# A change to a kernel

A Trainium2 kernel in raw Bass. Each change is traced through the code before it is run; then its result is given, and at the end why.

## The inputs

From the reference program:

~~~python
D_MODEL = 1024
BATCH = 1
SEQ = 1024
DEPTH = 1
N_MIXERS = 4
RMS_EPS = 1e-6
Q_BLOCK = 128
SSD_D_INNER = 2 * D_MODEL
SSD_HEAD_DIM = 64
SSD_HEADS = SSD_D_INNER // SSD_HEAD_DIM
SSD_GROUPS = 8
SSD_HEADS_PER_GROUP = SSD_HEADS // SSD_GROUPS
SSD_STATE = 128
SSD_CONV = 4
SSD_CHUNK = 128
SSD_CONV_DIM = SSD_D_INNER + 2 * SSD_GROUPS * SSD_STATE
SSD_IN_DIM = SSD_D_INNER + SSD_CONV_DIM + SSD_HEADS
SB_HEAD_DIM = 64
SB_HEADS = D_MODEL // SB_HEAD_DIM
LRU_WIDTH = 1408
LRU_BLOCKS = 16
LRU_BLOCK_DIM = LRU_WIDTH // LRU_BLOCKS
LRU_CONV = 4
LRU_C = 8.0
DIFF_HEAD_DIM = 64
DIFF_HEADS = D_MODEL // (2 * DIFF_HEAD_DIM)
ROPE_THETA = 10000.0
MOE_GROUPS = 4
MOE_EXPERTS_PER_GROUP = 8
MOE_EXPERTS = MOE_GROUPS * MOE_EXPERTS_PER_GROUP
MOE_TOP_K = 2
MOE_FF = 512
MOE_ROW_BLOCK = 128
kernel_name = 'hybrid_ssd_stickbreak_rglru_diffattn_hmoe'
~~~

The reference program's inputs, by name, type and shape:

~~~text
x: float32 [1, 1024, 1024]
positions: int32 [1, 1024]
norm_mix: float32 [1, 1024]
norm_ffn: float32 [1, 1024]
ssd_w_in: float32 [1, 1024, 6176]
ssd_conv_w: float32 [1, 4, 4096]
ssd_conv_b: float32 [1, 4096]
ssd_dt_bias: float32 [1, 32]
ssd_a_log: float32 [1, 32]
ssd_d: float32 [1, 32]
ssd_norm: float32 [1, 2048]
ssd_w_out: float32 [1, 2048, 1024]
sb_w_in: float32 [0, 1024, 3072]
sb_w_out: float32 [0, 1024, 1024]
lru_w_in: float32 [0, 1024, 2816]
lru_conv_w: float32 [0, 4, 1408]
lru_conv_b: float32 [0, 1408]
lru_w_rg: float32 [0, 16, 88, 88]
lru_b_rg: float32 [0, 16, 88]
lru_w_ig: float32 [0, 16, 88, 88]
lru_b_ig: float32 [0, 16, 88]
lru_lambda: float32 [0, 1408]
lru_w_out: float32 [0, 1408, 1024]
diff_w_in: float32 [0, 1024, 3072]
diff_q_norm: float32 [0, 64]
diff_k_norm: float32 [0, 64]
diff_lam_q1: float32 [0, 64]
diff_lam_k1: float32 [0, 64]
diff_lam_q2: float32 [0, 64]
diff_lam_k2: float32 [0, 64]
diff_sub_norm: float32 [0, 128]
diff_w_out: float32 [0, 1024, 1024]
moe_w_group: float32 [1, 1024, 4]
moe_b_group: float32 [1, 4]
moe_w_expert: float32 [1, 1024, 32]
moe_b_expert: float32 [1, 32]
moe_w_gate: float32 [1, 32, 1024, 512]
moe_w_up: float32 [1, 32, 1024, 512]
moe_w_down: float32 [1, 32, 512, 1024]
~~~

## The kernel

This version passes the check below. Parts that the changes do not touch are left out, as marked.

~~~python
from contextlib import ExitStack
import concourse.bass as bass
from concourse import mybir
ALU = mybir.AluOpType
ACT = mybir.ActivationFunctionType
AX = mybir.AxisListType
F32 = mybir.dt.float32
F32R = mybir.dt.float32r
I32 = mybir.dt.int32
U32 = mybir.dt.uint32
P = 128
EPS = 1e-6
HEAD_DIM = 64
GROUPS = 8
R = 4
STATE = 128
TAPS = 4
GCH = R * HEAD_DIM
TILES = 6
HALF = 512
UNITS = [(0, 0), (0, 1), (1, 0), (1, 1), (2, 0), (2, 1), (3, 0), (3, 1), (4, 0), (5, 0), (4, 1), (5, 1)]
NU = len(UNITS)
PLAN = {1: [11, NU + 0], 2: [NU + 1], 3: [NU + 2, NU + 3], 4: [NU + 4], 5: [NU + 5, NU + 6],
        6: [NU + 7], 7: [NU + 8, NU + 9], 8: [NU + 10]}
CYCLE = 16
# ... lines 26 to 35 left out
def bcast(ap, shape):
    return ap.to_broadcast(shape)
NPC = 12
class Weights:
    def __init__(self, nc, ctx, w_gate, w_up, w_down):
# ... lines 41 to 43 left out
        with ExitStack() as place:
            self.gu = [place.enter_context(nc.sbuf_tensor(f"w_gu{b}", self.shape, F32)) for b in range(2)]
        self.loaded = [[ctx.enter_context(nc.semaphore(f"w_loaded{b}_{j}")) for j in range(NPC)] for b in range(2)]
    def keep(self, nc, ctx):
        _, FF, D = self.src[2].shape
        for b in range(2):
            ctx.enter_context(nc.sbuf_tensor(f"place_gu{b}", self.shape, F32))
        self.d = [ctx.enter_context(nc.sbuf_tensor(f"w_d{b}", [P, FF // P, D], F32)) for b in range(2)]
    def load(self, sp, e, b, j):
        if j < 8:
            n = j // 2
            src = self.src[j % 2][bass.ds(e, 1)].rearrange("e (p k) f -> p (e k) f", p=P)[:, 2 * n:2 * n + 2, :]
            dst = self.gu[b][:, j % 2, 2 * n:2 * n + 2, :]
        else:
            n = j - 8
            src = self.src[2][bass.ds(e, 1)].rearrange("e (p k) d -> p (e k) d", p=P)[:, n:n + 1, :]
            dst = self.d[b][:, n:n + 1, :]
        sp.dma_start(dst, src).then_inc(self.loaded[b][j], 16)
# ... lines 62 to 64 left out
def mamba(nc, hacc, lg, weights, x, norm_w, w_in, conv_w, conv_b, dt_bias, a_log, d_skip, y_norm, w_out, acum_dram,
          norm2_w, w_group, w_expert, u2_dram):
    T, D = x.shape
    KD = D // P
    NT = T // P
    NH = GROUPS * R
    DIN = GROUPS * GCH
    XBC = DIN
    DTC = XBC + DIN + 2 * GROUPS * STATE
    CT = (DIN + 2 * GROUPS * STATE) // P
    LASTG = GROUPS - 1
    with ExitStack() as ctx:
        def sb(name, shape, dt=F32):
            return ctx.enter_context(nc.sbuf_tensor(name, shape, dt))
        def sem(name):
            return ctx.enter_context(nc.semaphore(name))
# ... lines 81 to 89 left out
        xbc = sb("xbc", [P, 2, 4, T])
        zs = sb("zs", [P, 2, T])
        E = sb("E", [P, 2, R, P])
        xdt = sb("xdt", [P, 2, GCH])
        xds = sb("xds", [P, 2, GCH])
# ... lines 95 to 101 stand in the diff
        yl = sb("yl", [P, 2, P], F32R)
        ms = sb("ms", [P, 2])
# ... lines 104 to 110 stand in the diff
        tri = sb("tri", [P, P])
        ones = sb("ones", [P, P])
        cw = sb("cw", [P, TAPS + 1, CT])
        dsk = sb("dsk", [P, 2 * GROUPS])
        nw = sb("nw", [P, 2 * GROUPS])
        alogb = sb("alogb", [P, NH])
        dtb = sb("dtb", [P, NH])
        ssq = sb("ssq", [P, NT])
        msx = sb("msx", [P, NT])
        rsx = sb("rsx", [P, NT])
        mhalf = sb("mhalf", [P, NT])
# ... lines 122 to 128 stand in the diff
        junk2 = raw[:].rearrange("p s n -> p (s n)")
        proj_ps = [ctx.enter_context(nc.psum_tensor(f"proj{j}", [P, 512], F32)) for j in range(2)]
        tcb_ps = [ctx.enter_context(nc.psum_tensor(f"tcb{j}", [P, 4, P], F32)) for j in range(2)]
        y_ps = ctx.enter_context(nc.psum_tensor("y_ps", [P, 2, GCH], F32))
        st_ps = ctx.enter_context(nc.psum_tensor("st_ps", [P, 2, GCH], F32))
        out_ps = [ctx.enter_context(nc.psum_tensor(f"out{j}", [P, 512], F32)) for j in range(2)]
# ... lines 135 to 157 left out
        cum_act = sem("cum_act")
# ... lines 159 to 169 left out
        unit_final = sem("unit_final")
        tcb_done = sem("tcb_done")
        btok_done = sem("btok_done")
# ... lines 173 to 186 stand in the diff
        ylo_done = sem("ylo_done")
        stat_mm = sem("stat_mm")
        ms_done = sem("ms_done")
# ... lines 190 to 199 left out
        u2T_done = sem("u2T_done")
        lg_mm = sem("lg_mm")
        lg_done = sem("lg_done")
# ... lines 203 to 208 stand in the diff
            return val(G, 1, 0)
        def wait(eng, s, G, per, add):
            if G[0] is None and G[1] * per + add <= 0:
                return
            eng.wait_ge(s, val(G, per, add))
        def pick(ap, G):
            return ap[:, bass.ds(gidx(G), 1)] if G[0] is not None else ap[:, G[1]:G[1] + 1]
        def unit_of(G, i):
            return (nxt(G), i - NU) if i >= NU else (G, i)
# ... lines 218 to 221 left out
        def steps(G):
            last = is_last(G)
            nolater = G[0] is None and G[1] >= LASTG - 1
            plan = {c: [i for i in PLAN[c] if not (last and i >= NU)] for c in PLAN}
# ... lines 226 to 230 left out
        def groups(eng, body):
            with eng.Fori(0, (GROUPS - 2) // 2) as i:
# ... lines 233 to 246 left out
        def _(sp):
# ... lines 248 to 250 left out
            def load_consts():
                sp.dma_start(dtb[:], dt_bias.partition_broadcast(P)).then_inc(consts_loaded, 16)
                sp.dma_start(alogb[:], a_log.partition_broadcast(P)).then_inc(consts_loaded, 16)
                sp.dma_start(dall, d_skip.partition_broadcast(P)).then_inc(consts_loaded, 16)
                sp.dma_start(rows[:, 0, :], conv_w.rearrange("k (n p) -> (k n) p", p=P)).then_inc(consts_loaded, 16)
                sp.dma_start(rows[0:CT, 1, :], conv_b.rearrange("(n p) -> n p", p=P)).then_inc(consts_loaded, 16)
                sp.dma_start(rows[CT:CT + 2 * GROUPS, 1, :], y_norm.rearrange("(n p) -> n p", p=P)
# ... lines 258 to 262 left out
            def column(G, t):
                if t < 2:
                    return val(G, GCH, XBC + t * P)
                if t < 4:
                    return val(G, STATE, XBC + DIN + (t - 2) * GROUPS * STATE)
                return val(G, GCH, (t - 4) * P)
# ... lines 269 to 271 left out
            def load_piece(G, what, place):
                piece_wait(sp, w_ready, G, place, -1)
                if what == "wo":
                    j = place - (0 if is_last(G) else 2)
                    row = val(G, GCH, (j // 2) * P)
# ... lines 277 to 280 left out
            def load_e(G, c):
                wait(sp, y_mm, G, NT, c - 1)
                src = acum_dram[bass.ds(val(G, NT * R, c * R), R), :].rearrange("r l -> (r l)").partition_broadcast(P)
                sp.dma_start(E[:, c % 2].rearrange("p r l -> p (r l)"), src).then_inc(e_loaded[c % 2], 16)
# ... lines 285 to 287 left out
            sp.dma_start(wdt.rearrange("p (k n) -> p k n", k=KD),
                         w_in[:, DTC + NH - P:DTC + NH].rearrange("(k p) n -> p k n", p=P)).then_inc(wdt_loaded, 16)
# ... lines 290 to 295 left out
            G0 = (None, 0)
            for j in range(2):
                sp.wait_ge(acT_sb, j + 1)
                sp.dma_start(acum_dram[j * P:(j + 1) * P, :], acs[:, j, :]).then_inc(acT_stored, 16)
# ... lines 300 to 305 left out
            def body(G):
                plan, early, late = steps(G)
                last = is_last(G)
                for c in range(1, 9):
# ... lines 310 to 313 left out
                    if last and c == 1:
                        wait(sp, gate_steps, G, 24, 1)
# ... lines 316 to 322 left out
            def load_first_experts(c):
                if c == 2:
                    wait(sp, proj_done, (None, LASTG), NU, NU)
# ... lines 326 to 337 left out
        def _(pool):
            nc.gpsimd.memset(ident[:], 0.0).then_inc(const_steps, 1)
# ... lines 340 to 342 left out
            nc.gpsimd.memset(S[:], 0.0).then_inc(const_steps, 1)
            nc.gpsimd.memset(xr[:], 0.0).then_inc(const_steps, 1)
            pool.wait_ge(const_steps, 6)
            nc.gpsimd.affine_select(out=ident[:], in_=ident[:], compare_op=ALU.not_equal, fill=1.0, base=0,
# ... lines 347 to 349 left out
            def low(dst, src, hi):
                return nc.gpsimd.tensor_tensor(dst, src, hi.bitcast(F32), ALU.subtract)
            def tile_low(t, half, slot):
                s = (t % 2, slice(half * 4, half * 4 + 4))
# ... lines 354 to 366 left out
            def piece(G, what, place):
# ... lines 368 to 371 left out
                        woh[:, j // 2, (j % 2) * 512:(j % 2) * 512 + 512]).then_inc(w_ready, 1)
                else:
# ... lines 374 to 379 stand in the diff
                for c in range(1, 9):
                    for what, place in early[c]:
                        piece(G, what, place)
                    k = c - 1
# ... lines 384 to 389 stand in the diff
            def root_h(k):
                if k is not None:
# ... lines 392 to 396 left out
        def _(act):
# ... lines 398 to 401 left out
            def free_slot(G, t):
                wait(act, proj_done, G, NU, (-1, 0, 2, 4, 6, 8)[t])
# ... lines 404 to 427 left out
            def copy_unit(G, i):
# ... lines 429 to 435 left out
                wait(act, proj_done, G, NU, i + 1)
                nc.scalar.activation(xr[:, half, 3:3 + HALF], proj_ps[i % 2][:], ACT.Copy).then_inc(raw_copied, 1)
            def tanh_unit(G, i, par):
                t, half = UNITS[i]
                cols = slice(half * HALF, half * HALF + HALF)
                if t < 4:
                    wait(act, conv_steps, G, 32, 4 * (i + 1))
                    nc.scalar.activation(xbc[:, par, t, cols], v[:], ACT.Tanh).then_inc(tanh_done, 1)
                else:
                    wait(act, proj_done, G, NU, i + 1)
                    if half == 0:
# ... lines 447 to 459 stand in the diff
                nc.scalar.activation(sq[:], ygf[:], ACT.Square).then_inc(sq_done, 1)
                for t in range(2):
                    nc.scalar.activation(yh[:, t, :], ygf[:, t, :], ACT.Copy, scale=nw[:, bass.ds(val(G, 2, t), 1)]
                                         ).then_inc(yhi_done, 1)
            def piece(G, what, place):
# ... lines 465 to 470 left out
                else:
                    H = nxt(G, 2) if place >= CYCLE else nxt(G)
                    free_slot(H, what)
                    tile_high(what, place % 2)
            def step_sizes():
                act.wait_ge(dt_steps, 3)
                nc.scalar.activation(tmp[2], tmp[2], ACT.Exp, scale=-1.0).then_inc(dt_act, 1)
                act.wait_ge(consts_loaded, 16 * 6)
                nc.scalar.activation(alogb[:], alogb[:], ACT.Exp).then_inc(dt_act, 1)
                act.wait_ge(dt_steps, 4)
                nc.scalar.activation(tmp[4], tmp[3], ACT.Ln).then_inc(dt_act, 1)
            def decays():
# ... lines 483 to 489 stand in the diff
                for j in range(2):
                    act.wait_ge(acT_mm, 2)
                    nc.scalar.activation(acs[:, j, :], st_ps[:, 0, j * P:(j + 1) * P], ACT.Copy).then_inc(acT_sb, 1)
                act.wait_ge(dt_steps, 15)
                nc.scalar.activation(dst[:].rearrange(flat), tmp[1], ACT.Exp).then_inc(cum_act, 1)
            G0 = (None, 0)
# ... lines 496 to 502 stand in the diff
                    for j in range(2):
                        act.wait_ge(dt_mm, j + 1)
# ... lines 505 to 514 left out
                tanh_unit(G0, i, 0)
                if half == 0 and t < 4:
                    act.wait_ge(proj_done, 2 * t + 2)
                    for q in (0, 1):
# ... lines 519 to 527 stand in the diff
                act.wait_ge(raw_loaded[place], 16 * (FIRST_PIECES // 2 + 1))
                act.wait_ge(proj_done, 11)
                tile_high(0, place)
            def body(G):
# ... lines 532 to 534 left out
                for c in range(1, 9):
# ... lines 536 to 539 left out
                    gated(G, k)
                    square_h(router_tile(last, c, 2))
# ... lines 542 to 548 stand in the diff
                    if c == 1:
                        for q in early[c][:2]:
# ... lines 551 to 585 left out
        def _(dve):
# ... lines 587 to 590 left out
            def channel_consts():
                dve.wait_ge(rows_T, 1)
                tT = y_ps[:].rearrange("p a n -> p (a n)")
# ... lines 594 to 596 left out
                vec.tensor_scalar(nw[:], tT[:, P + CT:P + CT + 2 * GROUPS], 0.5, None, ALU.mult).then_inc(halved, 1)
                dve.wait_ge(consts_loaded, 16 * 6)
                dh = dall.rearrange("p (n q) -> p n q", q=2)
                for q in range(2):
                    half_p = slice(q * HEAD_DIM, (q + 1) * HEAD_DIM)
# ... lines 602 to 614 left out
            for i in range(NT):
# ... lines 616 to 619 left out
                if i == NT // 2:
                    dve.wait_ge(wd_hi, 1)
                    vec.tensor_tensor(wl[:, 1], wdt.rearrange("p (k n) -> p k n", k=KD), wh[:, 1].bitcast(F32), ALU.subtract
                                      ).then_inc(wd_lo, 1)
                for j in range(2):
                    dve.wait_ge(uhi_done, 2 * i + j + 1)
                    cols = slice(i * P, (i + 1) * P)
                    vec.tensor_tensor(uTl[:, 4 * j:4 * j + 4, cols], tcb_ps[j][:],
                                      uTh[:, 4 * j:4 * j + 4, cols].bitcast(F32), ALU.subtract).then_inc(ulo_done, 1)
# ... lines 629 to 634 left out
            def gcr(ap):
                return ap.rearrange("p (g c r) -> p g c r", g=GROUPS, c=NT)
            def step_sizes():
                dve.wait_ge(dtT_mm, 2)
                b4 = dtb[:].rearrange("p (g r) -> p g r", g=GROUPS)
                for c in range(NT):
                    ins = vec.tensor_tensor(gcr(tmp[0])[:, :, c], tcb_ps[c // 4][:, c % 4, P - NH:P].rearrange("p (g r) -> p g r", g=GROUPS),
# ... lines 642 to 663 left out
                a4 = alogb[:].rearrange("p (g r) -> p g r", g=GROUPS)
                for g in range(GROUPS):
                    ins = vec.tensor_tensor(gcr(tmp[7])[:, g], dtT[:, g], a4[:, g:g + 1, :].to_broadcast([P, NT, R]), ALU.mult)
                    if g < GROUPS - 1:
                        ins.then_inc(halved, 1)
# ... lines 669 to 675 stand in the diff
                wait(dve, raw_copied, G, 8, i + 1)
                prev = i - 1 if i else -5
                wait(dve, unit_final, G, NU, prev + 1)
                n = 4 * i
                tile = (G, 2, t) if t < 2 else (G, 1, 2 * GROUPS + (t - 2) * GROUPS)
# ... lines 681 to 688 left out
            def final_unit(G, i, par):
                t, half = UNITS[i]
                cols = slice(half * HALF, half * HALF + HALF)
                wait(dve, tanh_done, G, NU, i + 1)
                if t < 4:
                    dst, src = xbc[:, par, t, cols], v[:]
# ... lines 695 to 754 stand in the diff
                    vec.scalar_tensor_tensor(yl[:, t, :], ygf[:, t, :], nw[:, bass.ds(val(G, 2, t), 1)],
                                             yh[:, t, :].bitcast(F32), ALU.mult, ALU.subtract).then_inc(ylo_done, 1)
            def mean_square(G, k):
                wait(dve, stat_mm, G, NT, k + 1)
                vec.tensor_scalar(ms[:, k % 2:k % 2 + 1], out_ps[0][:, 0:1], 1.0 / (4 * GCH), EPS, ALU.mult, ALU.add
# ... lines 760 to 766 left out
                                         ).then_inc(h_steps, 1)
            G0 = (None, 0)
# ... lines 769 to 776 stand in the diff
                if i == 2:
# ... lines 778 to 786 stand in the diff
                plan, early, late = steps(G)
                last = is_last(G)
                prev_b = None
                for c in range(1, 9):
                    k = c - 1
                    more = c < NT - 1 or not last
# ... lines 793 to 800 stand in the diff
                    mean_square_h(router_tile(last, c, 2))
                    if more:
# ... lines 803 to 809 stand in the diff
                    if A and A[1] < 8:
                        conv_unit(*A)
# ... lines 812 to 838 left out
        def _(pe):
# ... lines 840 to 844 left out
            def turn_rows():
                pe.wait_ge(consts_loaded, 16 * 6)
                nr = CT + 2 * GROUPS
                tT = y_ps[:].rearrange("p a n -> p (a n)")
                nc.tensor.transpose(tT[:, 0:P], rows[:, 0, :], ident[:])
                nc.tensor.transpose(tT[:, P:P + nr], rows[0:nr, 1, :], ident[0:nr, 0:nr]).then_inc(rows_T, 1)
            def unit(G, i, ks=range(KD)):
# ... lines 852 to 854 left out
                else:
                    wait(pe, w_ready, nxt(G, -1), CYCLE, FIRST_PIECES + TILE_PLACE[t] + 2)
                if i in (0, 1):
                    wait(pe, unit_final, G, NU, i - 1)
                elif i < 10:
                    wait(pe, raw_copied, G, 8, i - 1)
                else:
                    wait(pe, unit_final, G, NU, i - 1)
                cols = slice(half * HALF, half * HALF + HALF)
                for k in ks:
                    mm = mm3(proj_ps[i % 2][:], wh[:, t % 2, k, :], wl[:, t % 2, k, :],
                             uTh[:, k, cols], uTl[:, k, cols], k == 0, k == KD - 1)
                if ks[-1] == KD - 1:
                    mm.then_inc(proj_done, 1)
            def tcb(G, c):
                H, cc = (G, c) if c < 8 else (nxt(G), c - 8)
# ... lines 871 to 903 stand in the diff
                    mm = nc.tensor.matmul(out_ps[0][:, 0:1], sq[:, t, :], ones[:, 0:1], start=(t == 0), stop=(t == 1))
                mm.then_inc(stat_mm, 1)
            def project_out(G, k):
# ... lines 907 to 909 left out
                for j in (1, 0):
                    if j == 0:
                        wait(pe, ms_done, G, NT, k + 1)
                    for t in range(2):
                        cols = slice(j * 512, (j + 1) * 512)
                        mm = mm3(out_ps[j][:], yh[:, t, :], yl[:, t, :], woh[:, t, cols], wol[:, t, cols],
                                 t == 0, t == 1)
                    mm.then_inc(out_mm, 1)
            G0 = (None, 0)
            def steps_dt(j, ks):
                if ks[0] == 0:
                    pe.wait_ge(wd_lo, 1)
                for k in ks:
                    mm = mm3(out_ps[j][:], wh[:, 1, k, :], wl[:, 1, k, :], uTh[:, k, j * HALF:(j + 1) * HALF],
                             uTl[:, k, j * HALF:(j + 1) * HALF], k == 0, k == KD - 1)
                if ks[-1] == KD - 1:
                    mm.then_inc(dt_mm, 1)
            for i in range(NT):
                pe.wait_ge(xn_done, i + 1)
                for j in range(2):
                    if i >= 1:
                        pe.wait_ge(ulo_done, 2 * (i - 1) + j + 1)
                    for k in range(4):
                        col = (4 * j + k) * P
                        mm = nc.tensor.transpose(tcb_ps[j][:, k, :], xn[:, i % 2, col:col + P], ident[:])
                    mm.then_inc(xT_done, 1)
                if i >= NT // 2:
                    unit(G0, 0, range(2 * i - NT, 2 * i - NT + 2))
# ... lines 938 to 943 left out
            for c in range(NT):
                pe.wait_ge(dtc_done, c // 4 + 1)
                mm = nc.tensor.transpose(tcb_ps[c // 4][:, c % 4, :], dtc[:, c * P:(c + 1) * P], ident[:])
                if c % 4 == 3:
                    mm.then_inc(dtT_mm, 1)
            unit(G0, 1)
            unit(G0, 2)
            pe.wait_ge(dt_steps, 14)
            nc.tensor.matmul(y_ps[:, 0, :], tri[:], tmp[7], start=True, stop=True).then_inc(cum_mm, 1)
            nc.tensor.matmul(y_ps[:, 1, :], ones[:], tmp[7], start=True, stop=True).then_inc(cum_mm, 1)
            unit(G0, 3)
            pe.wait_ge(cum_act, 1)
            af = acum[:].rearrange("p g c r -> p (g c r)")
            for j in range(2):
                nc.tensor.transpose(st_ps[:, 0, j * P:(j + 1) * P], af[:, j * P:(j + 1) * P], ident[:]).then_inc(acT_mm, 1)
            for i in range(4, 10):
                unit(G0, i)
            tcb(G0, 0)
            unit(G0, 10)
# ... lines 963 to 969 stand in the diff
                for c in range(1, 9):
                    if plan[c]:
                        unit(*unit_of(G, plan[c][0]))
# ... lines 973 to 981 stand in the diff
                    turn_h(router_tile(last, c, 3), 1)
# ... lines 983 to 990 stand in the diff
                    return
                pe.wait_ge(u2_done, k + 1)
                wait(pe, unit_final, (None, LASTG), NU, NU)
                if k or j:
                    pe.wait_ge(u2T_done, 2 * k + j)
                for q in range(4):
                    col = (4 * j + q) * P
                    mm = nc.tensor.transpose(proj_ps[0][:, q * P:(q + 1) * P], u2[:, k % 2, col:col + P], ident[:])
                mm.then_inc(u2T_mm, 1)
            def logits(k):
# ... lines 1001 to 1004 left out
                for q in range(KD):
                    mm = nc.tensor.matmul(proj_ps[1][:, k * NL:(k + 1) * NL], u2T[:, q, :], wr[:, q, :],
                                          start=(q == 0), stop=(q == KD - 1))
                mm.then_inc(lg_mm, 1)
# ... lines 1009 to 1014 left out
def routing(nc, lg, ridx, etab, npairs, wtok, weights, xg, zero, ident, b_group, b_expert):
    NT = lg.shape[1]
    NL = EG + NE
    NTH = NT * P // P - 1
    with ExitStack() as ctx:
        def sb(name, shape, dt=F32):
            return ctx.enter_context(nc.sbuf_tensor(name, shape, dt))
        def sem(name):
            return ctx.enter_context(nc.semaphore(name))
        def psum(name, shape):
            return ctx.enter_context(nc.psum_tensor(name, shape, F32))
# ... lines 1026 to 1075 left out
        def _(pool):
# ... lines 1077 to 1091 left out
            g.memset(ident[:], 0.0).then_inc(const_steps, 1)
# ... lines 1093 to 1098 left out
        def _(act):
            act.wait_ge(steps, 7)
            nc.scalar.activation(g2[:], g1[:], ACT.Exp).then_inc(act_exp, 1)
            act.wait_ge(steps, 24)
            nc.scalar.activation(s8[:, 7, :], s8[:, 6, :], ACT.Exp).then_inc(act_exp, 1)
        @block.tensor
        def _(pe):
            pe.wait_ge(const_steps, 11)
            pe.wait_ge(steps, 29 + NT)
            flat = "p i e -> p (i e)"
# ... lines 1109 to 1118 left out
        def _(dve):
# ... lines 1120 to 1208 left out
            for q in range(4):
                n = slice(q * 4, q * 4 + 4)
                vec.tensor_tensor(hot[:, n], iota_p[:].unsqueeze(1).to_broadcast([P, 4, P]),
                                  place[:, n].unsqueeze(2).to_broadcast([P, 4, P]), ALU.is_equal).then_inc(hot_done, 1)
# ... lines 1213 to 1231 left out
def experts(nc, hacc, ridx, etab, npairs, wtok, weights, xg, zero, ident, u2_dram, y_dram, out):
    _, D, FF = weights.src[0].shape
    KD = D // P
    KF = FF // P
    NT = hacc.shape[1]
    T = NT * P
    RING = 4
    with ExitStack() as ctx:
        def sb(name, shape, dt=F32):
            return ctx.enter_context(nc.sbuf_tensor(name, shape, dt))
        def sem(name):
            return ctx.enter_context(nc.semaphore(name))
        def psum(name, shape):
            return ctx.enter_context(nc.psum_tensor(name, shape, F32))
# ... lines 1246 to 1261 left out
        y_ps = [psum(f"y3_{j}", [P, 512]) for j in range(2)]
# ... lines 1263 to 1279 left out
        y_mm = sem("y_mm3")
# ... lines 1281 to 1291 left out
        def wait(eng, s, p, b, per, add):
            if p[0] is None and val(p, b, per, add) <= 0:
                return
            eng.wait_ge(s, val(p, b, per, add))
# ... lines 1296 to 1307 left out
        def _(sp):
# ... lines 1309 to 1318 left out
            def load_down(p, b):
                e = sp.value_load(etab[0:1, bass.ds(val(p, b, 1, 0), 1)], min_val=0, max_val=NE - 1)
                for k in range(KF):
                    if k < KF - 1:
                        wait(sp, d_used, p, b, 3, k + 1 - 6)
                    else:
                        wait(sp, y_mm, p, b, 2, -2)
# ... lines 1326 to 1406 left out
        def _(pe):
            def turn_x(p, b, ahead):
# ... lines 1409 to 1412 left out
                for j in range(2):
                    for k in range(4):
                        mm = nc.tensor.transpose(tp[j][:, k, :], xk[:, 4 * j + k, :], ident[:])
                    mm.then_inc(turned, 1)
            def gate_up(p, b):
                wait(pe, xT_lo, p, b, 2, 2)
                wait(pe, hid_done, p, b, 1, 0)
                for j in range(8):
                    ps = (g_ps, u_ps)[j % 2]
                    wait(pe, w_lo, p, b, 8, j + 1)
                    for i in range(2):
# ... lines 1424 to 1427 left out
                        mm = nc.tensor.matmul(ps[:], xTh[:, b, k, :], wh[:, j % RING, f], start=False, stop=(k == KD - 1))
                    mm.then_inc(w_used, 1)
            def turn_hid(p, b):
# ... lines 1431 to 1433 left out
                for k in range(KF):
                    mm = nc.tensor.transpose(hT_ps[:, k, :], hk[:, k, :], ident[:])
                mm.then_inc(hT_mm, 1)
            def down(p, b):
                wait(pe, hT_done, p, b, 1, 1)
                for k in range(KF):
                    pe.wait_ge(weights.loaded[b][8 + k], val(p, 0, 8, 16))
                    for j in range(2):
                        if k == 0:
                            wait(pe, y_done, p, b, 2, j - 1)
                        mm = nc.tensor.matmul(y_ps[j][:], hT[:, b, k, :], weights.d[b][:, k, j * 512:(j + 1) * 512],
                                              start=(k == 0), stop=(k == KF - 1))
                        if k == KF - 1:
                            mm.then_inc(y_mm, 1)
                    if k < KF - 1:
                        mm.then_inc(d_used, 1)
# ... lines 1450 to 1462 left out
        def _(dve):
            vec = nc.vector
            def turn_x(p, b, ahead):
                par = (b + ahead) % 2
                for j in range(2):
                    wait(dve, xT_hi, p, b, 2, 2 * ahead + j + 1)
                    vec.tensor_tensor(xTl[:, par, 4 * j:4 * j + 4, :], tp[j][:], xTh[:, par, 4 * j:4 * j + 4, :].bitcast(F32),
                                      ALU.subtract).then_inc(xT_lo, 1)
# ... lines 1471 to 1474 left out
            def y_out(p, b):
                wait(dve, scattered[b], p, 0, 8, 0)
                for j in range(2):
                    wait(dve, y_mm, p, b, 2, j + 1)
                    vec.tensor_copy(yb[:, b, j * 512:(j + 1) * 512], y_ps[j][:]).then_inc(y_done, 1)
            def body(p, last):
                for b in range(2):
# ... lines 1482 to 1495 left out
                    wait(dve, y_mm, p, b, 2, -2)
# ... lines 1497 to 1508 left out
def layer(nc, x, norm_mix, norm_ffn, ssd_w_in, ssd_conv_w, ssd_conv_b, ssd_dt_bias, ssd_a_log, ssd_d, ssd_norm,
          ssd_w_out, moe_w_group, moe_b_group, moe_w_expert, moe_b_expert, moe_w_gate, moe_w_up, moe_w_down, out):
    T, D = x.shape[1:]
    with ExitStack() as ctx:
# ... lines 1513 to 1527 left out
        ident = ctx.enter_context(nc.sbuf_tensor("ident2", [P, P], F32))
# ... lines 1529 to 1551 left out
~~~

## The check

Each version is built for the chip and then run in the instruction-level simulator with its race detector on. The run must end, and the outputs must be finite and agree with the reference within bounds. A version can fail by a data race, a semaphore race, a deadlock, NaN or inf, wrong values, a read of memory that it has not written, or a refusal by the build. The simulator fills memory that was never written with NaN and refuses most reads of bytes that still belong to an earlier tile.

## Change 1, to the kernel above

~~~diff
--- before.py
+++ after.py
@@ -95,7 +95,6 @@
         btok = sb("btok", [P, 2, P])
         cbm = sb("cbm", [P, P])
         S = sb("S", [P, 2, GCH])
-        ysb = sb("ysb", [P, GCH])
         ygf = sb("ygf", [P, 2, P])
         sq = sb("sq", [P, 2, P])
         yh = sb("yh", [P, 2, P], F32R)
@@ -104,7 +103,7 @@
         rstd = sb("rstd", [P, 2])
         dtT = sb("dtT", [P, GROUPS, NT, R])
         acum = sb("acum", [P, GROUPS, NT, R])
-        eac = sb("eac", [P, GROUPS, NT, R])
+        EE = sb("EE", [P, 2, R, P])
         dst = sb("dst", [P, GROUPS, NT, R])
         dch = sb("dch", [P, GROUPS, NT, R])
         ident = sb("ident", [P, P])
@@ -122,7 +121,7 @@
         junk, xn, wb = xbc[:, 1, 0, :], xbc[:, 1, 1:3, :], xbc[:, 1, 3, :]
         wdt, dtc = xbc[:, 0, 0, :], xbc[:, 0, 1, :]
         tmp = [zs[:, j // 4, 256 * (j % 4):256 * (j % 4) + 256] for j in range(8)]
-        acs, rows, dall = sq, ygf, ysb[:, 0:NH]
+        acs, rows, dall = sq, ygf, EE[:, 0, 0, 0:NH]
         NL = EG + NE
         u2, u2T, wb2 = xbc[:, 0, 0:2, :], xbc[:, 0, 2, :].rearrange("p (k l) -> p k l", k=KD), xbc[:, 0, 3, :]
         wr = xr[:, 0, 0:KD * NL].rearrange("p (k n) -> p k n", k=KD)
@@ -173,14 +172,14 @@
         xdt_steps = sem("xdt_steps")
         cbm_done = sem("cbm_done")
         e_loaded = [sem(f"e_loaded{j}") for j in range(2)]
-        sub_steps = sem("sub_steps")
+        relu_done = sem("relu_done")
+        ce_done = sem("ce_done")
         exp_done = sem("exp_done")
         m_done = sem("m_done")
         y_mm = sem("y_mm")
         st_mm = sem("st_mm")
-        y_steps = sem("y_steps")
         s_steps = sem("s_steps")
-        yT_done = sem("yT_done")
+        ee_done = sem("ee_done")
         gate_steps = sem("gate_steps")
         sq_done = sem("sq_done")
         yhi_done = sem("yhi_done")
@@ -203,6 +202,8 @@
         def val(G, per, add):
             reg, off = G
             return off * per + add if reg is None else reg * (2 * per) + (off * per + add)
+        def states(n):
+            return n if n < NT else n - 1
         def nxt(G, n=1):
             return (G[0], G[1] + n)
         def gidx(G):
@@ -374,6 +375,15 @@
                     tile_low(what, place % 2, place % 2)
             for place in (0, 1):
                 piece((None, 0), 0, place)
+            def decayed_c(G, c):
+                if c % NT == 0:
+                    return
+                H, cc = (G, c) if c < 8 else (nxt(G), c - 8)
+                wait(pool, unit_final, H, NU, 7 if cc < 4 else 8)
+                wait(pool, ee_done, G, NT - 1, c if c < NT else c - 1)
+                rows_c = xbc[:, H[1] % 2, 3, cc * P:cc * P + P].unsqueeze(1).to_broadcast([P, R, P])
+                nc.gpsimd.tensor_tensor(EE[:, c % 2], EE[:, c % 2], rows_c, ALU.mult).then_inc(ce_done, 1)
+            decayed_c((None, 0), 1)
             def body(G):
                 plan, early, late = steps(G)
                 last = is_last(G)
@@ -384,6 +394,8 @@
                     wait(pool, ms_done, G, NT, k + 1)
                     nc.gpsimd.tensor_tensor(rstd[:, k % 2:k % 2 + 1], ms[:, k % 2:k % 2 + 1], mhalf[:, 0:1], ALU.pow
                                             ).then_inc(rstd_done, 1)
+                    if c < NT - 1 or not last:
+                        decayed_c(G, c + 1)
                     for what, place in late[c]:
                         piece(G, what, place)
                     root_h(router_tile(last, c, 2))
@@ -447,13 +459,27 @@
                         wait(act, gate_steps, G, 24, -12)
                     nc.scalar.activation(zs[:, t - 4, cols], proj_ps[i % 2][:], ACT.Tanh, scale=0.5
                                          ).then_inc(tanh_done, 1)
-            def exp_e(G, c):
-                wait(act, sub_steps, G, 32, 4 * c + 4)
+            def decay_rows(G, c):
+                wait(act, e_loaded[c % 2], G, 16 * NT // 2, 16 * (c // 2 + 1))
                 e = E[:, c % 2].rearrange("p r l -> p (r l)")
-                nc.scalar.activation(e, e, ACT.Exp).then_inc(exp_done, 1)
+                if c % NT:
+                    wait(act, y_mm, G, NT, c - 1)
+                    nc.scalar.activation(EE[:, c % 2].rearrange("p r l -> p (r l)"), e, ACT.Exp).then_inc(ee_done, 1)
+            def decay_between(G, c):
+                a = pick(acum, G) if c < 8 else pick(acum, nxt(G))
+                if c % NT:
+                    wait(act, ee_done, G, NT - 1, c if c < NT else c - 1)
+                for r in range(R):
+                    er = E[:, c % 2, r, :]
+                    nc.scalar.activation(er, er, ACT.Relu, bias=a[:, 0, c % 8, r:r + 1], scale=-1.0).then_inc(relu_done, 1)
+                wait(act, relu_done, G, 32, 4 * c + 4)
+                e = E[:, c % 2].rearrange("p r l -> p (r l)")
+                nc.scalar.activation(e, e, ACT.Exp, scale=-1.0).then_inc(exp_done, 1)
             def copy_b(G, c):
+                if c == NT - 1:
+                    return
                 wait(act, tcb_done, G, NT, c + 1)
-                wait(act, st_mm, G, NT, c - 1)
+                wait(act, st_mm, G, NT - 1, states(c - 1))
                 nc.scalar.activation(btok[:, c % 2, :], tcb_ps[c % 2][:, 2, :], ACT.Copy).then_inc(btok_done, 1)
             def gated(G, k):
                 wait(act, gate_steps, G, 24, 3 * k + 3)
@@ -483,7 +509,6 @@
                 flat = "p g c r -> p (g c r)"
                 act.wait_ge(cum_mm, 2)
                 nc.scalar.activation(acum[:].rearrange(flat), y_ps[:, 0, :], ACT.Copy).then_inc(cum_act, 1)
-                nc.scalar.activation(eac[:].rearrange(flat), y_ps[:, 0, :], ACT.Exp).then_inc(cum_act, 1)
                 nc.scalar.activation(dch[:].rearrange(flat), y_ps[:, 1, :], ACT.Exp).then_inc(cum_act, 1)
             def row_sums():
                 flat = "p g c r -> p (g c r)"
@@ -496,7 +521,7 @@
             for i in range(10):
                 t, half = UNITS[i]
                 if i == 8:
-                    act.wait_ge(cum_act, 4)
+                    act.wait_ge(cum_act, 3)
                 if t < 4:
                     copy_unit(G0, i)
                 if i == 0:
@@ -519,9 +544,11 @@
                         act.wait_ge(raw_loaded[q], 16 * (t + 3))
                         tile_high(t + 2, q)
                 if i == 6:
-                    exp_e(G0, 0)
+                    decay_rows(G0, 0)
+                    decay_between(G0, 0)
             copy_b(G0, 0)
-            exp_e(G0, 1)
+            decay_rows(G0, 1)
+            decay_between(G0, 1)
             copy_b(G0, 1)
             tanh_unit(G0, 10, 0)
             for place in (0, 1):
@@ -542,7 +569,8 @@
                     if prev_b is not None:
                         tanh_unit(*prev_b, (G[1] + 1) % 2)
                     if c < NT - 1 or not last:
-                        exp_e(G, c + 1)
+                        decay_rows(G, c + 1)
+                        decay_between(G, c + 1)
                     A = unit_of(G, plan[c][0]) if plan[c] else None
                     if A and A[1] < 8:
                         copy_unit(*A)
@@ -669,7 +697,7 @@
                 dve.wait_ge(halved, 5 + NT - 1 + GROUPS - 1)
                 link(ins)
             def decay_to_end():
-                dve.wait_ge(cum_act, 3)
+                dve.wait_ge(cum_act, 2)
                 link(vec.tensor_tensor(tmp[1], y_ps[:, 1, :], acum[:].rearrange("p g c r -> p (g c r)"), ALU.subtract))
             def conv_unit(G, i):
                 t, half = UNITS[i]
@@ -695,60 +723,58 @@
                 else:
                     dst, src = zs[:, t - 4, cols], proj_ps[i % 2][:]
                 vec.scalar_tensor_tensor(dst, dst, 1.0, src, ALU.add, ALU.mult).then_inc(unit_final, 1)
-            def sub_e(G, c):
-                wait(dve, e_loaded[c % 2], G, 16 * NT // 2, 16 * (c // 2 + 1))
-                a = pick(acum, G) if c < 8 else pick(acum, nxt(G))
-                for r in range(R):
-                    e = E[:, c % 2, r, :]
-                    vec.tensor_scalar(e, e, a[:, 0, c % 8, r:r + 1], 0.0, ALU.subtract, ALU.min).then_inc(sub_steps, 1)
             def spread(tab, G, c):
                 H = G if c < 8 else nxt(G)
                 return pick(tab, H)[:, 0, c % 8, :].unsqueeze(2).to_broadcast([P, R, HEAD_DIM])
             def heads(ap):
                 return ap.rearrange("p (r q) -> p r q", r=R)
             def prep(G, c):
-                wait(dve, btok_done, G, NT, c + 1)
+                if c == NT - 1:
+                    wait(dve, tcb_done, G, NT, c + 1)
+                else:
+                    wait(dve, btok_done, G, NT - 1, states(c) + 1)
                 wait(dve, y_mm, G, NT, c - 1)
                 tp = tcb_ps[c % 2]
                 vec.tensor_tensor(heads(xdt[:, c % 2, :]), heads(tp[:, 0:2, :].rearrange("p t q -> p (t q)")),
                                   spread(dtT, G, c), ALU.mult).then_inc(xdt_steps, 1)
                 wait(dve, m_done, G, NT, c)
                 vec.tensor_tensor(cbm[:], tp[:, 3, :], tri[:], ALU.mult).then_inc(cbm_done, 1)
-                wait(dve, xdt_steps, G, 2 * NT, 2 * c + 1)
-                wait(dve, st_mm, G, NT, c - 1)
-                vec.tensor_tensor(heads(xds[:, c % 2, :]), heads(xdt[:, c % 2, :]), spread(dst, G, c), ALU.mult
-                                  ).then_inc(xdt_steps, 1)
+                if c == NT - 1:
+                    return
+                wait(dve, xdt_steps, G, 2 * NT - 1, c + 1 + states(c))
+                wait(dve, st_mm, G, NT - 1, states(c - 1))
+                vec.scalar_tensor_tensor(heads(xds[:, c % 2, :]), heads(xdt[:, c % 2, :]), 1.0, spread(dst, G, c),
+                                         ALU.mult, ALU.mult).then_inc(xdt_steps, 1)
             def make_m(G, c):
                 wait(dve, exp_done, G, NT, c + 1)
                 wait(dve, cbm_done, G, NT, c + 1)
                 cb = cbm[:].unsqueeze(1).to_broadcast([P, R, P])
-                vec.tensor_tensor(E[:, c % 2], E[:, c % 2], cb, ALU.mult).then_inc(m_done, 1)
-            def y_and_state(G, c, last_chunk):
-                wait(dve, y_mm, G, NT, c + 1)
-                wait(dve, yT_done, G, NT, c)
-                vec.tensor_tensor(heads(ysb[:]), heads(y_ps[:, 0, :]), spread(eac, G, c), ALU.mult).then_inc(y_steps, 1)
-                wait(dve, y_steps, G, 2 * NT, 2 * c + 1)
-                vec.tensor_tensor(ysb[:], ysb[:], y_ps[:, 1, :], ALU.add).then_inc(y_steps, 1)
-                new = S[:, (c + 1) % 2, :]
-                wait(dve, st_mm, G, NT, c + 1)
-                if last_chunk:
+                vec.scalar_tensor_tensor(E[:, c % 2], E[:, c % 2], 1.0, cb, ALU.mult, ALU.mult).then_inc(m_done, 1)
+            def state(G, c):
+                if c == NT - 1:
+                    return
+                new, update = S[:, (c + 1) % 2, :], st_ps[:, c % 2, :]
+                wait(dve, st_mm, G, NT - 1, states(c) + 1)
+                wait(dve, y_mm, G, NT, c)
+                if c % NT == 0:
                     for j in range(2):
-                        vec.memset(new[:, j * P:(j + 1) * P], 0.0).then_inc(s_steps, 1)
+                        vec.tensor_copy(new[:, j * P:(j + 1) * P], update[:, j * P:(j + 1) * P]).then_inc(s_steps, 1)
                     return
-                wait(dve, s_steps, G, 2 * NT, 2 * c)
-                vec.tensor_tensor(heads(new), heads(S[:, c % 2, :]), spread(dch, G, c), ALU.mult).then_inc(s_steps, 1)
-                wait(dve, s_steps, G, 2 * NT, 2 * c + 1)
-                vec.tensor_tensor(new, new, st_ps[:, 0, :], ALU.add).then_inc(s_steps, 1)
+                wait(dve, s_steps, G, 2 * (NT - 1), 2 * c)
+                vec.scalar_tensor_tensor(heads(new), heads(S[:, c % 2, :]), 1.0, spread(dch, G, c), ALU.mult, ALU.mult
+                                         ).then_inc(s_steps, 1)
+                wait(dve, s_steps, G, 2 * (NT - 1), 2 * c + 1)
+                vec.tensor_tensor(new, new, update, ALU.add).then_inc(s_steps, 1)
             def gate(G, k):
                 par = G[1] % 2
                 cols = slice(k * P, k * P + P)
-                wait(dve, yT_done, G, NT, k + 1)
+                wait(dve, y_mm, G, NT, k + 1)
                 for t in range(2):
                     vec.scalar_tensor_tensor(ygf[:, t, :], xbc[:, par, t, cols], dsk[:, bass.ds(val(G, 2, t), 1)],
-                                             st_ps[:, 1, t * P:(t + 1) * P], ALU.mult, ALU.add).then_inc(gate_steps, 1)
+                                             y_ps[:, 0, t * P:(t + 1) * P], ALU.mult, ALU.add).then_inc(gate_steps, 1)
                 wait(dve, gate_steps, G, 24, 3 * k + 2)
                 wait(dve, unit_final, G, NU, 10 if k < 4 else 12)
-                vec.tensor_tensor(ygf[:], ygf[:], zs[:, :, cols], ALU.mult).then_inc(gate_steps, 1)
+                vec.scalar_tensor_tensor(ygf[:], ygf[:], 1.0, zs[:, :, cols], ALU.mult, ALU.mult).then_inc(gate_steps, 1)
             def gated_low(G, k):
                 wait(dve, yhi_done, G, 2 * NT, 2 * k + 2)
                 for t in range(2):
@@ -769,8 +795,6 @@
             for i in range(10):
                 if UNITS[i][0] < 4:
                     conv_unit(G0, i)
-                if i == 6:
-                    sub_e(G0, 0)
                 final_unit(G0, i, 0)
                 if i == 0:
                     step_sizes()
@@ -778,9 +802,8 @@
                     decay_to_end()
             prep(G0, 0)
             make_m(G0, 0)
-            sub_e(G0, 1)
             prep(G0, 1)
-            y_and_state(G0, 0, False)
+            state(G0, 0)
             make_m(G0, 1)
             final_unit(G0, 10, 0)
             def body(G):
@@ -793,8 +816,6 @@
                     gate(G, k)
                     if prev_b is not None and prev_b[1] < 8:
                         conv_unit(*prev_b)
-                    if more:
-                        sub_e(G, c + 1)
                     gated_low(G, k)
                     if prev_b is not None:
                         final_unit(*prev_b, (G[1] + 1) % 2)
@@ -803,7 +824,7 @@
                         prep(G, c + 1)
                     mean_square(G, k)
                     if c < NT or not last:
-                        y_and_state(G, c, c == NT - 1)
+                        state(G, c)
                     if more:
                         make_m(G, c + 1)
                     A = unit_of(G, plan[c][0]) if plan[c] else None
@@ -871,33 +892,38 @@
                 par = H[1] % 2
                 cols = slice(cc * P, cc * P + P)
                 wait(pe, unit_final, H, NU, 7 if cc < 4 else 8)
-                wait(pe, xdt_steps, G, 2 * NT, 2 * (c - 1))
-                wait(pe, btok_done, G, NT, c - 1)
+                wait(pe, xdt_steps, G, 2 * NT - 1, c - 1 + states(c - 1))
+                wait(pe, cbm_done, G, NT, c - 1)
+                wait(pe, btok_done, G, NT - 1, states(c - 1))
                 out = tcb_ps[c % 2]
-                for t in range(3):
+                for t in range(2 if c == NT - 1 else 3):
                     nc.tensor.transpose(out[:, t, :], xbc[:, par, t, cols], ident[:])
                 nc.tensor.matmul(out[:, 3, :], xbc[:, par, 2, cols], xbc[:, par, 3, cols], start=True, stop=True
                                  ).then_inc(tcb_done, 1)
             def scan(G, c):
-                H, cc = (G, c) if c < 8 else (nxt(G), c - 8)
-                wait(pe, s_steps, G, 2 * NT, 2 * c)
-                wait(pe, y_steps, G, 2 * NT, 2 * c)
-                nc.tensor.matmul(y_ps[:, 0, :], xbc[:, H[1] % 2, 3, cc * P:cc * P + P], S[:, c % 2, :], start=True, stop=True)
+                wait(pe, gate_steps, G, 24, 3 * (c - 1) + 2 if c else 0)
                 wait(pe, m_done, G, NT, c + 1)
-                for r in range(R):
-                    q = slice(r * HEAD_DIM, (r + 1) * HEAD_DIM)
-                    mm = nc.tensor.matmul(y_ps[:, 1, q], E[:, c % 2, r, :], xdt[:, c % 2, q], start=True, stop=True)
+                def out_of(r):
+                    return y_ps[r % 2 * HEAD_DIM:(r % 2 + 1) * HEAD_DIM, 0, r // 2 * P:(r // 2 + 1) * P]
+                def head(r):
+                    return slice(r * HEAD_DIM, (r + 1) * HEAD_DIM)
+                for pair in ((0, 1), (2, 3)):
+                    for r in pair:
+                        mm = nc.tensor.matmul(out_of(r), xdt[:, c % 2, head(r)], E[:, c % 2, r, :], start=True, stop=(c % NT == 0))
+                    if c % NT == 0:
+                        continue
+                    if pair[0] == 0:
+                        wait(pe, ce_done, G, NT - 1, c)
+                        wait(pe, s_steps, G, 2 * (NT - 1), 2 * c)
+                    for r in pair:
+                        mm = nc.tensor.matmul(out_of(r), S[:, c % 2, head(r)], EE[:, c % 2, r, :], start=False, stop=True)
                 mm.then_inc(y_mm, 1)
-                wait(pe, xdt_steps, G, 2 * NT, 2 * c + 2)
-                wait(pe, btok_done, G, NT, c + 1)
-                wait(pe, gate_steps, G, 24, 3 * c)
-                nc.tensor.matmul(st_ps[:, 0, :], btok[:, c % 2, :], xds[:, c % 2, :], start=True, stop=True).then_inc(st_mm, 1)
-            def turn_y(G, c):
-                wait(pe, y_steps, G, 2 * NT, 2 * c + 2)
-                wait(pe, s_steps, G, 2 * NT, 2 * c + 2)
-                for t in range(2):
-                    mm = nc.tensor.transpose(st_ps[:, 1, t * P:(t + 1) * P], ysb[:, t * P:(t + 1) * P], ident[:])
-                mm.then_inc(yT_done, 1)
+                if c == NT - 1:
+                    return
+                wait(pe, xdt_steps, G, 2 * NT - 1, c + 1 + states(c) + 1)
+                wait(pe, btok_done, G, NT - 1, states(c) + 1)
+                wait(pe, s_steps, G, 2 * (NT - 1), 2 * states(c - 1))
+                nc.tensor.matmul(st_ps[:, c % 2, :], btok[:, c % 2, :], xds[:, c % 2, :], start=True, stop=True).then_inc(st_mm, 1)
             def sum_squares(G, k):
                 wait(pe, sq_done, G, NT, k + 1)
                 for t in range(2):
@@ -963,7 +989,6 @@
             tcb(G0, 1)
             pe.wait_ge(acT_sb, 2)
             scan(G0, 0)
-            turn_y(G0, 0)
             def body(G):
                 plan, early, late = steps(G)
                 last = is_last(G)
@@ -973,9 +998,9 @@
                     turn_h(router_tile(last, c, 3), 0)
                     if c < NT - 1 or not last:
                         tcb(G, c + 1)
-                    sum_squares(G, c - 1)
                     if c < NT or not last:
                         scan(G, c)
+                    sum_squares(G, c - 1)
                     b = unit_b(plan, c)
                     if b is not None and c == 1:
                         unit(*unit_of(G, b))
@@ -983,8 +1008,6 @@
                     project_out(G, c - 1)
                     if b is not None and c > 1:
                         unit(*unit_of(G, b))
-                    if c < NT or not last:
-                        turn_y(G, c)
                     logits(router_tile(last, c, 3))
             def turn_h(k, j):
                 if k is None:
~~~

### Trace

1. Hunks in order.
 - `ysb` (1 KiB per partition) and `eac` (1 KiB) go; `EE` [P,2,R,P] (4 KiB) comes, and `dall` moves onto `EE[:,0,0,0:NH]`.
 - Semaphores `sub_steps`, `y_steps`, `yT_done` go; `relu_done`, `ce_done`, `ee_done` come; `states(n)` is added.
 - Pool gains `decayed_c`.
 - ACT: `decay_rows` and `decay_between` replace `exp_e`; `copy_b` skips chunk 7; the `cum_act` counts drop by one.
 - DVE: `sub_e` goes; `prep` makes no `xds` at chunk 7; `state` replaces `y_and_state`; `gate` reads `y_ps`.
 - PE: `tcb` has new waits; `scan` writes y transposed into `y_ps[:,0]` and alternates `st_ps[:, c%2]`; `turn_y` goes; `sum_squares` moves after `scan`.

2. `dall`. DVE reads it for `dsk`, and `EE[:,0]` is first overwritten by ACT at c=2 (c=0 writes no `EE`). ACT waits `y_mm` 1 there, which follows scan 0, `m_done` 1 and DVE's `halved` wait in the step-size code. The read is over by then.

3. `cum_act`. ACT now increments for `acum` (1), `dch` (2) and `dst` (3). `decay_to_end` waits 2, so both ACT reads of the `y_ps` bank have ended before DVE reads it. PE's wait of 1 still means `acum`. ACT's wait of 3 at i==8 means `dst`, and `prep(G0,0)` reads `dst` only after `btok_done`, later on ACT.

4. At i==6 ACT reads `acum` as a bias with no direct `cum_act` wait. Is it written? `e_loaded` follows SP's `acum_dram` stores, which follow `acT_sb`, `acT_mm`, and PE's `pe.wait_ge(cum_act, 1)`. Ordered.

5. Arithmetic: `Relu` with scale -1 and bias a_s gives max(a_s−a_l,0); `Exp` with scale -1 gives exp(min(a_l−a_s,0)), the old value. The in-place Relu waits for `ee_done`, so the raw rows were read first; the Exp waits `relu_done` 4c+4 (4, 8, ..., 36 at c=8).

6. `ee_done` and `ce_done` count chunks 1..7, seven per group. Chunk 1 waits 1, chunk 7 waits 7, and c=9 waits 8, chunk 1 of the next group. Both `c if c < NT else c - 1` and PE's `ce_done` value c agree. `EE[c%2]` is rewritten after `y_mm` c-1, which includes scan c-2, its last reader.

7. `decayed_c` reads C from tile 3 after `unit_final` 7 or 8, matching units 6 and 7. Can that C be overwritten early, also by `wb2` in the last group? PE's scan of chunk 7 waits `ce_done` 7, and DVE's gate of the next group waits a later `y_mm`; later tanh work follows `conv_steps` from DVE, and the printed SP wait on `gate_steps` for the last group follows that gate. Closed as far as printed.

8. `xdt_steps` has 15 per group. Before `xds`, c=0 waits 1, c=3 waits 7, c=8 waits 8+1+7=16, that is 15+1. `scan` waits 2 at c=0 and 17 at c=8. `tcb` at c=8 waits 14 (chunks 0..6), at c=9 waits 15. `cbm_done` c-1 covers DVE's last read of that tcb bank, needed since chunk 7 has no `xds`. `btok_done` and `st_mm` run 7 per group and `states` maps 8 to 7, 9 to 8.

9. `y_ps` accumulation. r=0 writes partitions 0-63, r=1 64-127, both columns 0:128; their `start=True` clears different quadrants, per the Trainium skill's PSUM page, where the zero region is the bank times the written quadrants. The S matmuls of pair (0,1) then accumulate before pair (2,3) starts and clears bits again. Pair (0,1) is finished then, so only bits and no data are lost. At c=0 and c=8 no S term is issued, and `stop=True` holds. M=64 at output partition 64 is a column start the skill allows. Channel order r//2, r%2 equals the old transposed layout.

10. `y_ps` collisions: `scan` waits `gate_steps` 3(c-1)+2 (2 at c=1, 23 at c=8), both PSUM reads of the earlier gate. `gate` waits `y_mm` k+1. Closed both ways.

11. `st_ps` is one bank with two halves. Could PE write half c%2 while DVE reads the other in `state(c-1)`? Chunks 1..6 first wait `s_steps` 2c for S, so `state(c-1)` is done. c=8 lacks that wait, but its own wait is `2 * states(7)` = 14, all seven states. No collision. `state` overwrites S after `y_mm` c, covering scan c-1; at c=8 that is scan 7, which read `S[:,1]`.

12. `turn_y` carried order for `sq`, `yh` and `yl`: `gate(k)` used to follow `yT_done`, which came after `sum_squares(k-1)` and `project_out(k-1)` on PE. Now `y_mm` k+1 precedes both. Does ACT's `square` of k race? DVE runs `mean_square(k-1)`, waiting `stat_mm` k, before `gate(k)`. So `sq` is safe.

13. For `yh` the same question concerns `project_out(k-1)`. The residual code on DVE is left out. `sum_squares(k)` overwrites `out_ps[0]` with only an `sq_done` wait, and that wait descends from `gate(k)`; this points to the residual, which must consume `out_mm`, preceding `gate(k)` on DVE. The printed lines support the order without quoting it. This is the weakest link.

14. `ygf`: `gated_low` waited `yhi_done`, and `stat_mm` follows `sq_done`; ACT's reads of k-1 are done before `gate(k)`.

15. Deadlock at middle c. PE `scan(c)` needs `m_done`, `ce_done`, `s_steps` from iteration c-1 and `gate(c-1)` from the start of iteration c, which needs only `y_mm` c. Pool waits `ms_done`, after `scan(c)`, then `ee_done` of c+1, which ACT makes after `y_mm` c. No loop. Pool's prologue `decayed_c(G0,1)` follows pieces ACT makes after proj 11; ACT made `ee_done` 1 earlier. In the last group c=8 calls no scan, prep or `decayed_c`; `ce_done` stops at chunk 7.

16. New operands: Pool multiplies SBUF by SBUF; each DVE op has at most one PSUM input; S and `EE` are fp32. Net space is +2 KiB per partition; the total cannot be formed from printed lines.

17. No fault found. The riskiest new access is ACT's overwrite of `sq`/`yh` after `turn_y` left; `wait(dve, stat_mm, G, NT, k + 1)` closes `sq`, and DVE's residual order closes `yh` by inference. The forecast is a pass, with residual doubt over that hidden order and space.

Verdict before the run: it passes the check (chance of passing: 77 in 100).

### Result

The version passed the check. It also gave the right result on a Trainium2 chip.

## Why change 1 passed

A near version failed with a data race:

~~~text
PsumBankConflict: PSUM bank conflict (core 0): DVE READ(tcb0) and the earlier Activation READ(tcb0) both use PSUM bank 2, partitions 0-31, and nothing orders them: the earlier instruction is Activation instruction #76 and engine DVE is only synchronized with Activation instructions through #75.
Prior Instruction I-1282 : ACT Activation wait:S[tcb_done]>=1 out=[dt.float32@btok_set:[[256, 128], [1, 128]]] in=[dt.float32@tcb0_set+256:[[512, 128], [1, 128]], 0, 1, 0] func=ActivationFunctionType.Copy  update:S[btok_done]++1
[cut]
~~~

From that version to this one:

~~~diff
--- before.py
+++ after.py
@@ -730,5 +730,8 @@
                 return ap.rearrange("p (r q) -> p r q", r=R)
             def prep(G, c):
-                wait(dve, tcb_done, G, NT, c + 1)
+                if c == NT - 1:
+                    wait(dve, tcb_done, G, NT, c + 1)
+                else:
+                    wait(dve, btok_done, G, NT - 1, states(c) + 1)
                 wait(dve, y_mm, G, NT, c - 1)
                 tp = tcb_ps[c % 2]
@@ -769,5 +772,5 @@
                 for t in range(2):
                     vec.scalar_tensor_tensor(ygf[:, t, :], xbc[:, par, t, cols], dsk[:, bass.ds(val(G, 2, t), 1)],
-                                             y_ps[:, k % 2, t * P:(t + 1) * P], ALU.mult, ALU.add).then_inc(gate_steps, 1)
+                                             y_ps[:, 0, t * P:(t + 1) * P], ALU.mult, ALU.add).then_inc(gate_steps, 1)
                 wait(dve, gate_steps, G, 24, 3 * k + 2)
                 wait(dve, unit_final, G, NU, 10 if k < 4 else 12)
@@ -899,16 +902,19 @@
                                  ).then_inc(tcb_done, 1)
             def scan(G, c):
-                wait(pe, gate_steps, G, 24, 3 * (c - 1))
+                wait(pe, gate_steps, G, 24, 3 * (c - 1) + 2 if c else 0)
                 wait(pe, m_done, G, NT, c + 1)
                 def out_of(r):
-                    return y_ps[r % 2 * HEAD_DIM:(r % 2 + 1) * HEAD_DIM, c % 2, r // 2 * P:(r // 2 + 1) * P]
+                    return y_ps[r % 2 * HEAD_DIM:(r % 2 + 1) * HEAD_DIM, 0, r // 2 * P:(r // 2 + 1) * P]
                 def head(r):
                     return slice(r * HEAD_DIM, (r + 1) * HEAD_DIM)
-                for r in range(R):
-                    mm = nc.tensor.matmul(out_of(r), xdt[:, c % 2, head(r)], E[:, c % 2, r, :], start=True, stop=(c % NT == 0))
-                if c % NT:
-                    wait(pe, ce_done, G, NT - 1, c)
-                    wait(pe, s_steps, G, 2 * (NT - 1), 2 * c)
-                    for r in range(R):
+                for pair in ((0, 1), (2, 3)):
+                    for r in pair:
+                        mm = nc.tensor.matmul(out_of(r), xdt[:, c % 2, head(r)], E[:, c % 2, r, :], start=True, stop=(c % NT == 0))
+                    if c % NT == 0:
+                        continue
+                    if pair[0] == 0:
+                        wait(pe, ce_done, G, NT - 1, c)
+                        wait(pe, s_steps, G, 2 * (NT - 1), 2 * c)
+                    for r in pair:
                         mm = nc.tensor.matmul(out_of(r), S[:, c % 2, head(r)], EE[:, c % 2, r, :], start=False, stop=True)
                 mm.then_inc(y_mm, 1)
~~~

The easiest break was a `tcb_ps` bank read by two engines. In `copy_b`, ACT copies slot 2 of `tcb_ps[c % 2]`; in `prep`, DVE reads slots 0, 1 and 3 of the same bank. The message gives the rule: two reads of one bank and quadrant by two engines need an order. The Trainium skill's PSUM page agrees: ScalarE and VectorE reads collide even at disjoint columns.

`wait(dve, btok_done, G, NT - 1, states(c) + 1)` makes DVE start after ACT's copy. At chunk 7 `copy_b` returns, so `tcb_done` is enough.

The near version waited only on `tcb_done`. Its message names ACT I-1282, waiting `S[tcb_done]>=1` and incrementing `btok_done`, against a DVE read of tcb0: `copy_b(G0, 0)` and likely the `xdt` multiply of `prep(G0, 0)`.

Two other differing places are not run separately. Its `y_ps` halves, 2 × 256 fp32, share one 2 KiB bank, and `3 * (c - 1)` did not wait for the latest gate's reads; now `+ 2` does. It also started all four heads before accumulating, so heads 2 and 3 cleared the bits of 0 and 1; pairs avoid that.

The trace in hindsight. The forecast was right. Steps 9 and 10 decided most of it: the pairs finish before the next `start=True`, and `gate_steps` 2 at c=1 and 23 at c=8 cover both gate reads. Step 8's counts hold (1, 7, 16; 2, 17; 14, 15), and so does step 11's 14.

Missing is the place where the near version failed: step 8 counts `btok_done` for `states` and guards the tcb bank against PE only, without asking whether ACT and DVE read it together.

Steps 2, 4, 7 and 13 rest partly on left-out lines; step 13 infers the `yh` order. The run settles step 13's order and step 16's space for the simulator; the chip's right result fits both.

To carry over. When a wait on an engine's copy is swapped for a wait on the producer, check whether that engine also reads the same PSUM bank. Where chunks skip the copy, wait on the copy for the others and recount its semaphore.
